# A change to a kernel

A Trainium2 kernel in raw Bass. Each change is traced through the code before it is run; then its result is given, and at the end why.

## The inputs

From the reference program:

~~~python
D_MODEL = 1024
BATCH = 1
SEQ = 512
DEPTH = 1
DIFF_HEADS = 4
DIFF_HD = 64
DIFF_VD = 2 * DIFF_HD
DIFF_W = DIFF_HEADS * DIFF_VD
NSA_HEADS = 8
NSA_KV = 2
NSA_GQ = NSA_HEADS // NSA_KV
NSA_HD = 64
NSA_W = NSA_HEADS * NSA_HD
MIX_W = DIFF_W + NSA_W
CMP_LEN = 32
CMP_STRIDE = 16
CMP_HIDDEN = 256
SLC_BLOCK = 64
SLC_TOPK = 16
WINDOW = 512
Q_BLOCK = 128
SLC_Q_CHUNK = 64
N_BUCKETS = 32
MAX_DISTANCE = 128
N_BIAS_HEADS = DIFF_HEADS + NSA_HEADS
D_FF = -(-8 * D_MODEL // (3 * 256)) * 256
NSA_KV_W = NSA_KV * NSA_HD
N_IN = 3 * DIFF_HEADS * 2 * DIFF_HD + NSA_W + 6 * NSA_KV_W + 3 * NSA_HEADS
NEG = -1e30
EPS = 1e-6
kernel_name = "hymba_diff_nsa_block"
_drawn_inputs = setup_inputs
def setup_inputs(seed: int = 0) -> dict:
    key = jax.random.key(seed)
    ks = jax.random.split(key, 24)
    f32 = jnp.float32
    nrm = lambda k, shape, s: (jax.random.normal(k, shape, f32) * s)
    gain = lambda k, shape: 1.0 + 0.05 * jax.random.normal(k, shape, f32)
    L = DEPTH
    return {
        "x": jax.random.normal(ks[0], (BATCH, SEQ, D_MODEL), f32),
        "norm1": gain(ks[1], (L, D_MODEL)),
        "w_in": nrm(ks[2], (L, D_MODEL, N_IN), D_MODEL ** -0.5),
        "lambda_q1": nrm(ks[3], (L, DIFF_HD), 0.1),
        "lambda_k1": nrm(ks[4], (L, DIFF_HD), 0.1),
        "lambda_q2": nrm(ks[5], (L, DIFF_HD), 0.1),
        "lambda_k2": nrm(ks[6], (L, DIFF_HD), 0.1),
        "diff_subln": gain(ks[7], (L, DIFF_VD)),
        "cmp_pos_k": nrm(ks[8], (L, CMP_LEN, NSA_HD), 0.5),
        "cmp_w1_k": nrm(ks[9], (L, CMP_LEN * NSA_HD, CMP_HIDDEN), (CMP_LEN * NSA_HD) ** -0.5),
        "cmp_w2_k": nrm(ks[10], (L, CMP_HIDDEN, NSA_HD), CMP_HIDDEN ** -0.5),
        "cmp_pos_v": nrm(ks[11], (L, CMP_LEN, NSA_HD), 0.5),
        "cmp_w1_v": nrm(ks[12], (L, CMP_LEN * NSA_HD, CMP_HIDDEN), (CMP_LEN * NSA_HD) ** -0.5),
        "cmp_w2_v": nrm(ks[13], (L, CMP_HIDDEN, NSA_HD), CMP_HIDDEN ** -0.5),
        "nsa_norm": gain(ks[14], (L, NSA_W)),
        "w_out": nrm(ks[15], (L, MIX_W, D_MODEL), MIX_W ** -0.5),
        "norm2": gain(ks[16], (L, D_MODEL)),
        "w_gate": nrm(ks[17], (L, D_MODEL, D_FF), D_MODEL ** -0.5),
        "w_up": nrm(ks[18], (L, D_MODEL, D_FF), D_MODEL ** -0.5),
        "w_down": nrm(ks[19], (L, D_FF, D_MODEL), D_FF ** -0.5),
        "rel_bias": nrm(ks[20], (N_BUCKETS, N_BIAS_HEADS), 0.5),
        "final_norm": gain(ks[21], (D_MODEL,)),
    }
def setup_inputs(seed=0):
    import zlib
    import numpy as np
    out = dict(_drawn_inputs(seed))
    spreads = {}
    factors = {'lambda_q1': 4.361, 'lambda_k1': 3.167, 'lambda_q2': 8.0}
    for name, (base, spread) in spreads.items():
        noise = np.random.default_rng([zlib.crc32(name.encode()), seed]).standard_normal(out[name].shape)
        drawn = base * np.exp(spread * noise) if base else spread * noise
        out[name] = __import__('jax').numpy.asarray(drawn.astype(out[name].dtype))
    for name, factor in factors.items():
        out[name] = (out[name] * factor).astype(out[name].dtype)
    return out
~~~

## The kernel

This version passes the check below. Parts that the changes do not touch are left out, as marked.

~~~python
import math
from contextlib import ExitStack
import numpy as np
import concourse.bass as bass
from concourse import mybir
F32 = mybir.dt.float32
F32R = mybir.dt.float32r
ALU = mybir.AluOpType
ACT = mybir.ActivationFunctionType
AX = mybir.AxisListType
P = 128
D = 1024
T = 512
NT = T // P
KT = D // P
DIFF_HEADS, HD = 4, 64
NSA_HEADS, GROUPS = 8, 2
HEADS_PER_GROUP = NSA_HEADS // GROUPS
NHEADS = DIFF_HEADS + NSA_HEADS
N_BUCKETS, MAX_DISTANCE = 32, 128
CMP_LEN, CMP_STRIDE, CMP_HIDDEN = 32, 16, 256
N_CMP = (T - CMP_LEN) // CMP_STRIDE + 1
NC = 32
D_FF = 2816
FT = D_FF // P
FP = FT // 2
# ... lines 27 to 29 left out
SCALE = HD ** -0.5
# ... lines 31 to 39 left out
E_SLOTS = 4
# ... lines 41 to 92 left out
T1, T3, T2, T4 = range(4)
PRODUCTS = [(A11, ("w", 0, 0), 0), (S3, ("sum", T3), 1), (S1, ("sum", T1), 0), (S2, ("sum", T2), 2),
            (A12, ("w", 1, 0), 0), (S4, ("w", 1, 1), 1), (A22, ("sum", T4), 0)]
N_PROD = len(PRODUCTS)
RUNNING = (3,)
QUARTERS = [[(0, 0, 1)], [(1, 1, -1), (1, 0, 1)], [(1, 1, 1), (0, 1, 1)], [(0, 1, -1), (1, 1, -1), (1, 0, 1)], [(0, 0, 1)],
# ... lines 99 to 104 stand in the diff
N_PAIR = (FT - F0) // 2
UNITS = [(A11, ("w", 0, 0)), (A12, ("w", 1, 0)), (S2, ("sum", T2)), (S3, ("sum", T3)),
         (A22, ("sum", T4)), (S1, ("sum", T1)), (S4, ("w", 1, 1))]
N_UNIT = len(UNITS)
BY_DVE = (0, 2, 4, 6)
X_ORDER = [A11, A12, S2, S3, A22, S1, S4]
# ... lines 111 to 121 left out
def plan_sums():
    todo = []
    for blocks in ((0, 1, 2, 3), (4, 5, 6, 7)):
        for to, begin, add in SUMS:
            todo += [("mixed", to, (b,), begin, add) for b in blocks]
    for to, begin, add in OF_DOWN:
        for g in range(GROUPS_M):
            todo.append(("down", to, (g,), T3, ("w", 0, 0)) if to == T2 and g >= COPIED_T2 else ("down", to, (g,), begin, add))
# ... lines 130 to 132 left out
def plan_chunks():
# ... lines 134 to 145 left out
    chunks += [("down", (n, g)) for n in range(N_PROD) for g in range(GROUPS_M)]
# ... lines 147 to 168 left out
def hymba_block(nc, x, norm1, w_in, lambda_q1, lambda_k1, lambda_q2, lambda_k2, diff_subln,
# ... lines 170 to 182 left out
    in_place = [down_from + GROUPS_M + i for i in range(COPIED_T2, GROUPS_M)] + [down_from + 3 * GROUPS_M + i for i in range(GROUPS_M)]
# ... lines 184 to 260 left out
    for a in range(2):
        first = ended[job_of[("c", a)]]
# ... lines 263 to 297 left out
    def place_of_probs(s):
# ... lines 299 to 305 left out
        first = 6 * P if i == 0 and s < last_free and (s // NT) % 2 else (0, P, 3 * P)[i]
        return 0, first, (i + 1) * P
    def held_by(s):
        which, lo, n = place_of_probs(s)
# ... lines 310 to 328 left out
    with ExitStack() as ctx:
        def sem(name):
            return ctx.enter_context(nc.semaphore(name))
        def sb(name, shape, dt=F32, stack=ctx):
            return stack.enter_context(nc.sbuf_tensor(name, shape, dt))
        ps = [ctx.enter_context(nc.psum_tensor(f"bank{b}", [P, 512], F32)) for b in range(8)]
        PROJ, TURN = ps[0:2], ps[4:6]
# ... lines 336 to 344 left out
        stat = sb("stat", [P, 64])
# ... lines 346 to 363 left out
        with ExitStack() as second_r:
            form_lo_b = sb("form_lo_b", [P, N_PROD, FP - SPLIT_M, HALF], F32R, second_r)
            high0_b = sb("high0_b", [P, FP - SPLIT_M, HALF], F32R, second_r)
# ... lines 367 to 371 left out
        with ExitStack() as attention:
            mix = sb("mix", [P, NT, D], F32, attention)
# ... lines 374 to 380 left out
            E = sb("E", [P, E_SLOTS, 512], F32, attention)
# ... lines 382 to 397 left out
        with ExitStack() as swiglu:
# ... lines 399 to 405 left out
            with ExitStack() as after:
                high1 = sb("high1", [P, FP, HALF], F32R, after)
                xlast = sb("xlast", [P, NT, D], F32, after)
# ... lines 409 to 411 left out
            final_g = sb("final_g", [P, D], F32, swiglu)
            sb("under_gate_n", [P, 2 * T], F32, swiglu)
            gate_n = sb("gate_n", [P, 2, T], F32, swiglu)
# ... lines 415 to 427 left out
        s_ss, s_half, s_dvar = sem("s_ss"), sem("s_half"), sem("s_dvar")
# ... lines 429 to 439 left out
        s_coefs, s_resid = sem("s_coefs"), sem("s_resid")
        s_gn, s_un, s_nb_t, s_nb = sem("s_gn"), sem("s_un"), sem("s_nb_t"), sem("s_nb")
        s_last, s_gx = sem("s_last"), sem("s_gx")
# ... lines 443 to 445 left out
        s_silu, s_prod, s_forms = sem("s_silu"), sem("s_prod"), sem("s_forms")
        s_fhi, s_flo, s_dlo, s_run = sem("s_fhi"), sem("s_flo"), sem("s_dlo"), sem("s_run")
        s_copied, s_added = [sem(f"s_copied{i}") for i in range(4)], [sem(f"s_added{i}") for i in range(4)]
        s_y, s_ya, s_out = sem("s_y"), sem("s_ya"), sem("s_out")
        s_dve = sem("s_dve")
        C_N1, C_N2, C_SUB, C_NSA, C_POS = 0, 8, 16, 17, 21
        N_ROWS = 53
        PAIRS = [(ps[2], ps[3]), (ps[4], ps[5]), (ps[6], ps[7])]
        RING = [ps[3], ps[4], ps[5], ps[2], ps[0], ps[6], ps[7], ps[1]]
        NORM_BANK = ps[2]
        norm_b = first_p = sq
        x_pair = {A11: xa[:, 0], A12: xa[:, 1], S2: xs[:, 0], S3: xs[:, 1], A22: xs[:, 2], S1: xs[:, 3], S4: x7}
        quarter = {A11: (0, 0), A12: (0, 1), A22: (1, 1)}
        x_save = nc.dram_tensor("x_save", (NT, P, D), F32).ap()
        mixed_sums = nc.dram_tensor("mixed_sums", (len(SUMS), 4 * P, (FT - F0) * P), F32).ap()
        def form(a, m0, m1):
            return form_a[:, a, m0:m1, :] if m1 <= SPLIT_M else form_b[:, a, m0 - SPLIT_M:m1 - SPLIT_M, :]
        def form_lo(a, m0, m1):
            return form_lo_a[:, a, m0:m1, :] if m1 <= SPLIT_M else form_lo_b[:, a, m0 - SPLIT_M:m1 - SPLIT_M, :]
        def high(n, m0, m1):
            if n % 2:
                return high1[:, m0:m1, :]
            return high0_a[:, m0:m1, :] if m1 <= SPLIT_M else high0_b[:, m0 - SPLIT_M:m1 - SPLIT_M, :]
# ... lines 469 to 478 left out
        sums = nc.dram_tensor("down_sums", (3, FP, P, 512), F32).ap()
        down0 = index[("down", (0, 0))]
        NORMED = [(2, 1), (3, 1), (0, 0), (1, 0), (0, 1), (1, 1), (2, 0), (3, 0)]
        adds = [(n, rows_, dh, u) for n in range(N_PROD) for rows_, dh, _ in QUARTERS[n] for u in range(2)]
        def added(eng, upto, rows_, dh, u):
            counts = [i + 1 for i, x_ in enumerate(adds) if x_[0] < upto and x_[1:] == (rows_, dh, u)]
            if counts:
                eng.wait_ge(s_resid, counts[-1])
        def taken(eng, n):
            if n == 0 or n in RUNNING:
                eng.wait_ge(s_run, 2 * ((0,) + RUNNING).index(n) + 2)
            else:
                eng.wait_ge(s_resid, max(i + 1 for i, x_ in enumerate(adds) if x_[0] == n))
        def wv_hi(k):
            return w_hi[:, k % SPLIT_SLOTS, :]
        def wv_lo(k):
            return w_lo[:, k % SPLIT_SLOTS, :]
# ... lines 496 to 522 left out
        def chunk_src(k):
            kind, a = chunks[k]
            if kind == "down":
                n, g = a
                return part(PRODUCTS[n][1], g)
# ... lines 528 to 565 left out
        def probs(s):
            which, lo, n = place_of_probs(s)
# ... lines 568 to 713 left out
        def _(pe):
            def three(o, a_hi, a_lo, b_hi, b_lo, first, last):
                nc.tensor.matmul(o, a_hi, b_hi, start=first, stop=False)
                nc.tensor.matmul(o, a_hi, b_lo, start=False, stop=False)
                return nc.tensor.matmul(o, a_lo, b_hi, start=False, stop=last)
# ... lines 719 to 738 left out
            def proj_piece(j, piece):
# ... lines 740 to 764 left out
                elif kind in ("vg", "dv"):
# ... lines 766 to 770 left out
                    for kt in range(2 * (piece % 4), 2 * (piece % 4) + 2):
                        kw = chunks_of(j)[kt // 4]
                        c = (kt % 4) * n
                        mm = three(o, xT_hi[:, kt, t * P:(t + 1) * P], xT_lo[:, kt, t * P:(t + 1) * P],
                                   wv_hi(kw)[:, c:c + n], wv_lo(kw)[:, c:c + n], kt == 0, kt == KT - 1)
                elif kind == "h":
# ... lines 777 to 781 left out
                    for jj in range(2):
# ... lines 783 to 786 left out
                        mm = nc.tensor.matmul(o, both, wv_lo(kw)[:, c:c + CMP_HIDDEN], start=False,
# ... lines 788 to 790 left out
                elif kind == "ht":
                    pe.wait_ge(s_gelu_d, 2)
                    for kv in range(2):
                        for m in range(2):
                            c = (2 * kv + m) * GROUPS * NC
                            mm = nc.tensor.transpose(bank[:, c:c + GROUPS * NC], hid_rows[:, 2 * kv + m, :],
                                                     ident[0:GROUPS * NC, 0:GROUPS * NC])
                elif kind == "hc":
# ... lines 799 to 802 left out
                    for g in range(GROUPS):
                        for m in range(2):
                            mm = nc.tensor.matmul(bank[0:NC, P + g * HD:P + (g + 1) * HD], hid[:, 1, (m * GROUPS + g) * NC:(m * GROUPS + g + 1) * NC],
                                                  w2[:, 1, m, :], start=m == 0, stop=m == 1)
                else:
                    mm = columns(bank, chunks_of(j)[0], piece)
                if piece == PIECES.get(kind, 8) - 1:
                    mm.then_inc(s_job, 1)
# ... lines 811 to 825 left out
            def scores(s):
# ... lines 827 to 832 left out
                if kind == "cmp":
                    for hh in range(NSA_HEADS):
                        o = bank[:, :].rearrange("p (z h n) -> p z h n", z=2, h=NSA_HEADS)[:, :, hh, :]
                        mm = nc.tensor.matmul(o, q_nsa[:, hh, i * P:(i + 1) * P], kc_s[:, :, hh // HEADS_PER_GROUP, :],
                                              start=True, stop=True)
                else:
# ... lines 839 to 847 left out
                    mm = nc.tensor.matmul(bank[:, 0:n], q, k_lo, start=False, stop=True)
                mm.then_inc(s_qk, 1)
            def turn_probs(s):
# ... lines 851 to 860 left out
                for j in range(2 if kind == "cmp" else i + 1):
                    mm = nc.tensor.transpose(TURN[n % 2][:, j * P:(j + 1) * P], E[:, s % E_SLOTS, j * P:(j + 1) * P],
                                             ident[:, :])
                mm.then_inc(s_turn, 1)
            def values(s):
# ... lines 866 to 874 left out
                if kind == "cmp":
                    for g in range(GROUPS):
                        mm = nc.tensor.matmul(bank[:, g * 256:(g + 1) * 256], probs(s)[:, g * P:(g + 1) * P],
                                              vc_bd[:, g, :], start=True, stop=True)
                elif len(units[n]) > 1:
                    for s_ in units[n]:
                        i = slots[s_][3]
                        for j in range(i + 1):
                            v = v_nsa[:, b, j, g * HD:(g + 1) * HD]
                            for half in (0, HD):
                                mm = nc.tensor.matmul(bank[half:half + HD, i * HD:(i + 1) * HD],
                                                      probs(s_)[:, j * P + half:j * P + half + HD], v,
                                                      start=j == 0, stop=j == i)
                else:
                    i = slots[s][3]
                    for j in range(i + 1):
                        v = v_nsa[:, b, j, g * HD:(g + 1) * HD] if kind == "nsa" else v_diff[:, j, h * P:(h + 1) * P]
                        mm = nc.tensor.matmul(bank[:, 0:v.shape[1]], probs(s)[:, j * P:(j + 1) * P], v,
                                              start=j == 0, stop=j == i)
                mm.then_inc(s_pv, 1)
# ... lines 895 to 897 left out
            nc.tensor.matmul(ps[6][0:NHEADS, 0:384], relb[:, :], choice[:, :], start=True, stop=True).then_inc(s_bvec_p, 1)
            pe.wait_ge(s_ident, 16)
            def turn_x(t, kts):
                for kt in kts:
                    mm = nc.tensor.transpose(ps[kt][:, t * P:(t + 1) * P], mix[:, t, kt * P:(kt + 1) * P], ident[:, :])
                    if t == NT - 1:
                        mm.then_inc(s_tp, 1)
            for t in range(NT):
                pe.wait_ge(s_norm, t + 1)
                turn_x(t, range(6))
                if t == 1:
                    pe.wait_ge(s_rows, 16 * 6)
                    nc.tensor.transpose(ps[7][:, 0:N_ROWS], rows[0:N_ROWS, :], ident[0:N_ROWS, 0:N_ROWS]).then_inc(s_cols_t, 1)
# ... lines 911 to 917 left out
            for j, kt, low in BEGIN:
# ... lines 919 to 926 left out
                nc.tensor.matmul(PROJ[j][:, :], wv_hi(j)[:, kt * P:(kt + 1) * P], (xT_lo if low else xT_hi)[:, kt, :],
                                 start=kt == 0 and not low, stop=False)
            for j in range(2):
                pe.wait_ge(s_split, j + 1)
                for kt in range(KT):
                    mm = nc.tensor.matmul(PROJ[j][:, :], wv_lo(j)[:, kt * P:(kt + 1) * P], xT_hi[:, kt, :], start=False,
                                          stop=kt == KT - 1)
                mm.then_inc(s_job, 1)
# ... lines 935 to 967 left out
            for dh in range(2):
                for t in range(NT if dh == 0 else 2):
                    for piece in range(2, 4):
                        proj_piece(job_of[("od", (dh, t))], piece)
            pe.wait_ge(s_evac, job_of[("od", (0, 3))] + 1)
            for i in range(4):
# ... lines 974 to 985 stand in the diff
            pe.wait_ge(s_tlo, KT + 4)
            for kind, bank, t in (("gate", GATE[0], 0), ("up", UP[0], 2)):
                pe.wait_ge(s_evac, job_of[("od", (1, t))] + 1)
                low_done(pe, index[(kind, 0)])
                for kt in range(4):
                    columns(bank, index[(kind, 0)], kt)
# ... lines 992 to 994 left out
            for kind, bank in (("gate", GATE[0]), ("up", UP[0])):
                for kt in range(4, KT):
                    mm = columns_low_last(bank, index[(kind, 0)], kt)
                mm.then_inc(s_chunk, 1)
            for f in range(1, F0):
                for kind, bank, read in (("gate", GATE[f % 2], s_gn), ("up", UP[f % 2], s_un)):
# ... lines 1001 to 1004 left out
                    for kt in range(KT):
                        mm = columns(bank, k, kt)
                    mm.then_inc(s_chunk, 1)
                    if k == index[("gate", 1)]:
                        pe.wait_ge(s_inv, 3 + NT)
                        for t in range(NT):
                            mm = nc.tensor.transpose(NORM_BANK[:, t * P:(t + 1) * P], stat[:, 52 + t:53 + t].to_broadcast([P, P]), ident[:, :])
                        mm.then_inc(s_nb_t, 1)
# ... lines 1013 to 1018 left out
            for p_ in range(N_PAIR):
                for j in range(N_UNIT):
# ... lines 1021 to 1032 left out
                    for z in range(2):
                        o = bank[:, HALF * z:HALF * z + HALF]
                        for kt in range(4):
                            w = slice(2 * P * kt + P * z, 2 * P * kt + P * z + P)
                            nc.tensor.matmul(o, wv_hi(k)[:, w], x_hi(a)[:, kt, :], start=kt == 0, stop=False)
                            nc.tensor.matmul(o, wv_hi(k)[:, w], x_lo(a)[:, kt, :], start=False, stop=False)
                            mm = nc.tensor.matmul(o, wv_lo(k)[:, w], x_hi(a)[:, kt, :], start=False, stop=kt == 3)
                    mm.then_inc(s_chunk, 1)
            unit_taken(pe, N_UNIT * N_PAIR - 5)
            for n in range(N_PROD):
                before = [i for i in range(n) if PRODUCTS[i][2] == PRODUCTS[n][2]]
# ... lines 1044 to 1047 left out
                for g in range(GROUPS_M - LAST_GROUPS if n == N_PROD - 1 else GROUPS_M):
                    product_ready(n, g)
                    for m in range(*tiles_of(g)):
                        for u in range(2):
                            mm = product(n, g, u, m)
                    mm.then_inc(s_chunk, 1)
            n = N_PROD - 1
            for g in range(GROUPS_M - LAST_GROUPS, GROUPS_M):
                product_ready(n, g)
# ... lines 1057 to 1063 stand in the diff
            def weights_hi(k):
                if k >= len(chunks):
                    return
                n = chunk_cols(k)
                raw_landed(act, k)
                place_free(act, k - SPLIT_SLOTS)
                nc.scalar.copy(wv_hi(k)[:, 0:n], raw_at(k)[:, 0:n]).then_inc(s_whi, 1)
            def square(src, junk, col, n):
                if n >= 2:
                    act.wait_ge(s_ss, n - 1)
                nc.scalar.activation(junk, src, ACT.Square, accum_out=stat[:, col:col + 1]).then_inc(s_ss, 1)
            def root(a, b, width, bias=None):
                nc.scalar.activation(stat[:, 32 + a:32 + b], stat[:, a:b], ACT.Sqrt, scale=1.0 / width,
                                     bias=eps[:, 0:1] if bias is None else bias).then_inc(s_root, 1)
            def mixed_root(a, b, n):
                act.wait_ge(s_dvar, n)
                nc.scalar.activation(stat[:, 32 + a:32 + b], stat[:, a:b], ACT.Sqrt).then_inc(s_root, 1)
# ... lines 1081 to 1083 left out
            def evac_hi(j, unit):
# ... lines 1085 to 1091 left out
                half = slice(unit * HD, (unit + 1) * HD)
# ... lines 1093 to 1126 left out
            def exps(s):
# ... lines 1128 to 1133 left out
                if kind == "cmp":
                    nc.scalar.activation(E[:, s % E_SLOTS, 0:n], ps[score_at[s]][:, 0:n], ACT.Exp, scale=-1.0).then_inc(s_exp, 1)
                else:
                    to = ps[score_at[s]] if kind == "diff" and b == 1 else E[:, s % E_SLOTS, :]
                    nc.scalar.activation(to[:, 0:n], ps[score_at[s]][:, 0:n], ACT.Exp, scale=-1.0,
                                         bias=nmax[:, s % 8:s % 8 + 1], accum_out=total).then_inc(s_exp, 1)
            def copy_turned(s):
# ... lines 1141 to 1146 left out
                if held_by(s) is not None:
                    act.wait_ge(s_pv, held_by(s) + 1)
                nc.scalar.copy(probs(s), TURN[n % 2][:, 0:w]).then_inc(s_pt, 1)
            def gather_diff(s):
# ... lines 1151 to 1158 left out
                nc.scalar.activation(bank[:, P:2 * P], bank[:, 0:P], ACT.Square, accum_out=stat[:, c:c + 1]).then_inc(s_odf, 1)
# ... lines 1160 to 1171 left out
            for t in range(NT):
# ... lines 1173 to 1175 left out
                act.wait_ge(s_ss, t + 1)
# ... lines 1177 to 1195 left out
            for s in range(n_steps + 6):
# ... lines 1197 to 1223 left out
                if last_nsa - NT < s - 6 <= last_nsa:
                    t = slots[s - 6][3]
                    act.wait_ge(s_of, of_upto[unit_of[s - 6]])
                    square(mix[:, t, 512:1024], mixT[:, 14 + t % 2, :], t, 4 + t)
                if s == last_nsa + 7:
                    mixed_root(0, 4 + 4 * EARLY_DIFF, 1)
                if s == n_slots + 2:
                    nc.scalar.activation(stat[:, 63:64], stat[:, 62:63], ACT.Sqrt)
# ... lines 1232 to 1237 left out
            def square_out(dh, t):
                act.wait_ge(s_evac, job_of[("od", (dh, t))] + 1)
                square(xres[:, t, dh * 512:(dh + 1) * 512], E[:, t % 2, :], 20 + 4 * dh + t, 8 + 4 * dh + t)
# ... lines 1241 to 1251 left out
            act.wait_ge(s_half, 1)
            root(20, 24, D)
            act.wait_ge(s_nb_t, 1)
            nc.scalar.copy(norm_b[:, :], NORM_BANK[:, :]).then_inc(s_nb, 1)
            act.wait_ge(s_evac, n_jobs)
            act.dma_start(x_save.rearrange("t p n -> p t n"), xres[:, :, :]).then_inc(s_saved, 16)
            def form_high(n, g):
                m0, m1 = tiles_of(g)
                nc.scalar.copy(high(n, m0, m1), form(PRODUCTS[n][0], m0, m1)).then_inc(s_fhi, 1)
            def first_high(m):
                act.wait_ge(s_prod, 2 * m + 1)
                nc.scalar.copy(high(0, m, m + 1), form(A11, m, m + 1)).then_inc(s_fhi, 1)
# ... lines 1264 to 1275 left out
            for f in range(F0):
                weights_hi(index[("gate", f)] + SPLIT_SLOTS)
                act.wait_ge(s_gn, f + 1)
                nc.scalar.activation(gate_n[:, f % 2, :], gate_n[:, f % 2, :], ACT.Silu).then_inc(s_silu, 1)
# ... lines 1280 to 1284 left out
            def silu_half(half, n):
                act.wait_ge(s_units, n)
                nc.scalar.activation(gate_n[:, half, :], gate_n[:, half, :], ACT.Silu).then_inc(s_silu, 1)
# ... lines 1288 to 1300 left out
                        silu_half(0, (N_UNIT - 1) * p_ + 1)
                    if j == 5:
                        silu_half(1, (N_UNIT - 1) * p_ + 4)
            first_high(FP - 1)
            nc.scalar.activation(stat[:, 63:64], stat[:, 62:63], ACT.Sqrt)
            def square_last(n):
# ... lines 1307 to 1316 stand in the diff
                    weights_hi(index[("down", (n, g))] + SPLIT_SLOTS)
                    if n < N_PROD - 1:
                        if n == 0 and g == 0:
                            act.wait_ge(s_forms, FP)
                            act.dma_start(final_g[:, :], final_norm.partition_broadcast(P)).then_inc(s_final_g, 16)
                        form_high(n + 1, g)
                    if n == 1 and g == 1:
                        for u in range(2):
                            added(act, 1, 0, 0, u)
                            nc.scalar.copy(run[:, u, :], PAIRS[0][u][:, :]).then_inc(s_run, 1)
                    if g == 1 and n in (4, 5, 6):
                        for i in (2 * (n - 4), 2 * (n - 4) + 1):
# ... lines 1329 to 1337 stand in the diff
                                 scale=stat[:, 59:60]).then_inc(s_ya, 1)
            act.wait_ge(s_ya, 1)
            act.dma_start(out[0, T - P:T, 512:1024], xlast[:, NT - 1, 512:1024]).then_inc(s_out, 16)
        @block.vector
        def _(dve):
            chain = [0]
            def link(ins):
                chain[0] += 1
                ins.then_inc(s_dve, 1)
                dve.wait_ge(s_dve, chain[0])
            inverted = [0]
            def invert(a, b):
                inverted[0] += 1
                dve.wait_ge(s_root, inverted[0])
                nc.vector.reciprocal(stat[:, 32 + a:32 + b], stat[:, 32 + a:32 + b]).then_inc(s_inv, 1)
                dve.wait_ge(s_inv, inverted[0])
            def lambda_products():
                dve.wait_ge(s_lamin, 16 * 4)
                for n in range(2):
                    ins = nc.vector.tensor_tensor_reduce(out=lam_in[:, 2 * n, :], in0=lam_in[:, 2 * n, :],
                                                         in1=lam_in[:, 2 * n + 1, :], scale=1.0, scalar=0.0, op0=ALU.mult,
                                                         op1=ALU.add, accum_out=lam[:, n:n + 1])
                ins.then_inc(s_lamdot, 1)
            def lambda_value():
                dve.wait_ge(s_lamexp, 1)
                link(nc.vector.tensor_tensor(lam[:, 5:6], lam[:, 3:4], lam[:, 2:3], ALU.subtract))
                link(nc.vector.tensor_scalar(lam[:, 6:7], lam[:, 5:6], -LAMBDA_INIT, None, ALU.add))
            def mean_squares(h0, h1):
                a, b = 4 * h0, 4 * h1
                dve.wait_ge(s_odf, b)
                if h0 == 0:
                    share = dsum[:, a:b]
                    link(nc.vector.scalar_tensor_tensor(out=share, in0=share, scalar=EPS, in1=share, op0=ALU.mult, op1=ALU.mult))
# ... lines 1371 to 1373 left out
                nc.vector.scalar_tensor_tensor(out=stat[:, 4 + a:4 + b], in0=stat[:, 4 + a:4 + b], scalar=1.0 / P,
                                               in1=share, op0=ALU.mult, op1=ALU.add).then_inc(s_dvar, 1)
            def scale_diff(h):
                for t in range(NT):
                    m = mix[:, t, h * P:(h + 1) * P]
                    ins = nc.vector.tensor_scalar(m, m, stat[:, 36 + 4 * h + t:37 + 4 * h + t], None, ALU.mult)
                ins.then_inc(s_scaled, 1)
            def split_lo(n, kt, bank, gain):
                dve.wait_ge(s_thi, n + 1)
                nc.vector.scalar_tensor_tensor(out=xT_lo[:, kt, :], in0=bank[:, :], scalar=cols[:, gain:gain + 1],
                                               in1=xT_hi[:, kt, :].bitcast(F32),
                                               op0=ALU.mult, op1=ALU.subtract).then_inc(s_tlo, 1)
            def evac(j, unit):
# ... lines 1387 to 1389 left out
                half = slice(unit * HD, (unit + 1) * HD)
                if kind == "c":
# ... lines 1392 to 1394 left out
                    for par in range(2):
# ... lines 1396 to 1398 left out
                        ins = nc.vector.tensor_tensor(z[par * HD:(par + 1) * HD, :, unit, 0:N_CMP], src,
                                                      pos.unsqueeze(2).to_broadcast([HD, 16, N_CMP]), ALU.add)
                elif kind == "vg":
                    for t in (2 * a, 2 * a + 1):
                        nc.vector.tensor_copy(gates[:, t, :], ps[2 + t][:, 2 * P:V_COLS])
                        ins = nc.vector.tensor_copy(v_nsa[:, :, t, :], ps[2 + t][:, 0:2 * P].rearrange("p (b n) -> p b n", b=2))
                elif kind == "dv":
                    pair, tt = a
                    ins = nc.vector.tensor_copy(v_diff[:, 2 * tt:2 * tt + 2, 2 * P * pair:2 * P * (pair + 1)],
                                                bank[:, :].rearrange("p (t n) -> p t n", t=2))
                elif kind == "h":
                    high, low = (bank[z * GROUPS * NC:(z + 1) * GROUPS * NC, 0:CMP_HIDDEN].rearrange("p (m n) -> p m n", m=2)
                                 for z in range(2))
                    z = hid_rows[:, 2 * a:2 * a + 2, :]
                    link(nc.vector.tensor_copy(z, low))
                    ins = nc.vector.tensor_tensor(z, high, z, ALU.add)
                elif kind == "ht":
                    ins = nc.vector.tensor_scalar(hid, bank[:, 0:4 * GROUPS * NC].rearrange("p (v n) -> p v n", v=2), 0.5, None,
                                                  ALU.mult)
                elif kind == "hc":
                    dve.wait_ge(s_kchi, 1)
                    k_hi, k_lo = (kc_s[:, z, :, :].rearrange("p g n -> p (g n)") for z in range(2))
                    link(nc.vector.tensor_tensor(k_lo[0:HD, :], bank[0:HD, 0:GROUPS * NC], k_hi[0:HD, :].bitcast(F32), ALU.subtract))
                    nc.vector.tensor_copy(k_hi[HD:P, :], k_hi[0:HD, :])
                    nc.vector.tensor_copy(k_lo[HD:P, :], k_lo[0:HD, :])
                    for g in range(GROUPS):
                        for hh in range(HEADS_PER_GROUP):
                            ins = nc.vector.tensor_copy(vc_bd[hh * NC:(hh + 1) * NC, g, hh * HD:(hh + 1) * HD],
                                                        bank[0:NC, P + g * HD:P + (g + 1) * HD])
                elif kind == "mt":
                    dve.wait_ge(s_mthi, mt_order.index(a) + 1)
                    gain = C_NSA + a - 4 if a >= 4 else C_SUB
                    ins = nc.vector.scalar_tensor_tensor(out=mix_lo(a), in0=bank[:, :], scalar=cols[:, gain:gain + 1],
                                                         in1=mix_hi(a).bitcast(F32), op0=ALU.mult, op1=ALU.subtract)
                elif kind == "og":
# ... lines 1434 to 1436 left out
                    ins = nc.vector.scalar_tensor_tensor(out=z, in0=bank[:, :], scalar=stat[:, 32 + t:33 + t], in1=z,
                                                         op0=ALU.mult, op1=ALU.add)
                elif kind == "od":
                    dh, t = a
                    z = xres[:, t, dh * 512:(dh + 1) * 512]
                    ins = nc.vector.tensor_tensor(z, z, bank[:, :], ALU.add)
                elif kind in ("q", "dq"):
                    dve.wait_ge(s_hi, hi_before[j] + unit + 1)
                    q = q_nsa[:, 2 * a + unit, :] if kind == "q" else q_diff[:, a % 2, unit, :]
                    ins = nc.vector.scalar_tensor_tensor(out=q[HD:P, :], in0=bank[half, :], scalar=-SCALE,
                                                         in1=q[0:HD, :].bitcast(F32), op0=ALU.mult, op1=ALU.subtract)
                elif kind == "dk":
                    dve.wait_ge(s_hi, hi_before[j] + unit + 1)
                    hi, lo = (k_diff[half, a % 2, z, unit, :] for z in range(2))
                    ins = nc.vector.tensor_tensor(lo, bank[half, :], hi.bitcast(F32), ALU.subtract)
                else:
                    hi, lo = (k_nsa[:, z, 2 * (a == "kw") + unit, :] for z in range(2))
                    dve.wait_ge(s_hi, hi_before[j] + 2 * unit + 2)
                    for rows_ in (slice(0, HD), slice(HD, P)):
                        ins = nc.vector.tensor_tensor(lo[rows_, :], bank[half, :], hi[rows_, :].bitcast(F32), ALU.subtract)
                if unit == DVE_UNITS.get(kind, 1) - 1:
                    ins.then_inc(s_evac, 1)
            def gelu_product(n):
                dve.wait_ge(s_gelu_a, n + 1)
                nc.vector.scalar_tensor_tensor(out=(gelu_rows, hid_rows)[n], in0=gelu_rows, scalar=1.0, in1=hid_rows,
                                               op0=ALU.add, op1=ALU.mult).then_inc(s_gelu_d, 1)
            def weights_high(k):
# ... lines 1464 to 1466 left out
                nc.vector.tensor_copy(wv_hi(k)[:, 0:n], raw_at(k)[:, 0:n]).then_inc(s_whi1, 1)
# ... lines 1468 to 1476 left out
            def add_bias(s):
# ... lines 1478 to 1493 left out
                nc.vector.tensor_tensor_reduce(out=bank[:, 0:n], in0=bank[:, 0:n],
                                               in1=bias[:, m % BIAS_SLOTS, 512 - n:512], scale=1.0, scalar=3.0e38,
                                               op0=ALU.add, op1=ALU.min, accum_out=nmax[:, s % 8:s % 8 + 1]).then_inc(s_add, 1)
            def weigh(s):
# ... lines 1498 to 1509 left out
                if kind == "nsa" and i == NT - 1:
# ... lines 1511 to 1513 left out
                    for t in range(NT):
                        z = slice(s - NT + 1 + t, s - NT + 2 + t)
                        ins = nc.vector.tensor_scalar(coef[:, z], ssum[:, z], gates[:, t, c:c + 1], None, ALU.mult)
# ... lines 1517 to 1526 left out
            def gather(s):
# ... lines 1528 to 1533 left out
                if kind == "nsa":
# ... lines 1535 to 1537 left out
                    first = b == 0 and h < late_head
                    if first and len(units[n]) > 1:
                        z = bank[:, 0:NT * HD].rearrange("p (t n) -> p t n", t=NT)
                        c = coef[:, s - NT + 1:s + 1].unsqueeze(2).to_broadcast([P, NT, HD])
                        ins = nc.vector.tensor_tensor(mix[:, :, 512 + h * HD:512 + (h + 1) * HD], z, c, ALU.mult)
# ... lines 1543 to 1639 left out
            def sum_halves():
                nc.vector.tensor_tensor(stat[:, 20:24], stat[:, 20:24], stat[:, 24:28], ALU.add).then_inc(s_half, 1)
            dve.wait_ge(s_ss, 16)
# ... lines 1643 to 1645 left out
            def split_down(k):
# ... lines 1647 to 1650 left out
                nc.vector.tensor_tensor(wv_lo(k)[:, 0:n], raw_at(k)[:, 0:n],
                                        wv_hi(k)[:, 0:n].bitcast(F32), ALU.subtract).then_inc(s_dlo, 1)
# ... lines 1653 to 1656 left out
            def add_quarter(n):
                pair = PAIRS[PRODUCTS[n][2]]
                if n in RUNNING:
                    at_ = 2 * RUNNING.index(n)
                    for u in range(2):
                        dve.wait_ge(s_run, at_ + u + 1)
                        nc.vector.tensor_tensor(run[:, u, :], run[:, u, :], pair[u][:, :], ALU.add).then_inc(s_run, 1)
                for rows_, dh, sign in QUARTERS[n]:
                    dve.wait_ge(s_back[(rows_, dh)], 16)
                    for u in range(2):
# ... lines 1667 to 1672 left out
                        nc.vector.tensor_tensor(z, z, what, ALU.add if sign > 0 else ALU.subtract).then_inc(s_resid, 1)
            early, late_ = slice(0, HALF), slice(HALF, T)
            def normal_columns(kt):
                x_ = x_full[:, kt, :]
                link(nc.vector.tensor_tensor(x_, xT_hi[:, kt, :].bitcast(F32), xT_lo[:, kt, :].bitcast(F32), ALU.add))
                nc.vector.tensor_tensor(x_, x_, NORM_BANK[:, :], ALU.mult).then_inc(s_xfull, 1)
# ... lines 1679 to 1689 left out
            def swiglu_tile(f):
# ... lines 1691 to 1695 left out
                if f % 2 == 0:
                    nc.vector.tensor_tensor(form(A11, *one)[:, 0, :], gate_n[:, 0, early], up_n[:, 0, early], ALU.mult)
                    nc.vector.tensor_tensor(a21, gate_n[:, 0, late_], a21, ALU.mult).then_inc(s_prod, 1)
                else:
                    a11, a12, a22, s1, s2, s3, s4 = (form(a, *one)[:, 0, :] for a in (A11, A12, A22, S1, S2, S3, S4))
                    nc.vector.tensor_tensor(a22, gate_n[:, 1, late_], up_n[:, 1, late_], ALU.mult)
                    nc.vector.tensor_tensor(a12, gate_n[:, 1, early], up_n[:, 1, early], ALU.mult).then_inc(s_prod, 1)
# ... lines 1703 to 1706 left out
                    nc.vector.tensor_tensor(s4, a12, s2, ALU.add).then_inc(s_forms, 1)
# ... lines 1708 to 1712 left out
            for f in range(F0):
# ... lines 1714 to 1716 left out
                nc.vector.tensor_tensor(gate_n[:, f % 2, :], GATE[f % 2][:, :], norm_b[:, :], ALU.mult).then_inc(s_gn, 1)
# ... lines 1718 to 1725 left out
                nc.vector.tensor_tensor(up_n[:, f % 2, :], UP[f % 2][:, :], norm_b[:, :], ALU.mult).then_inc(s_un, 1)
# ... lines 1727 to 1730 left out
            def pair_products(p_):
# ... lines 1732 to 1736 left out
                nc.vector.tensor_tensor(a11, gate_n[:, 0, early], up_n[:, 0, early], ALU.mult).then_inc(s_prod, 1)
                nc.vector.tensor_tensor(a12, gate_n[:, 0, late_], up_n[:, 0, late_], ALU.mult)
                nc.vector.tensor_tensor(a22, gate_n[:, 1, late_], up_n[:, 1, late_], ALU.mult)
                nc.vector.tensor_tensor(a21, gate_n[:, 1, early], a21, ALU.mult).then_inc(s_prod, 1)
            def pair_forms(p_):
# ... lines 1742 to 1745 left out
                link(nc.vector.tensor_tensor(s1, a21, a22, ALU.subtract))
                nc.vector.tensor_tensor(s3, a11, a21, ALU.subtract)
                link(nc.vector.tensor_tensor(s2, s1, a11, ALU.subtract))
                nc.vector.tensor_tensor(s4, a12, s2, ALU.add).then_inc(s_forms, 1)
# ... lines 1750 to 1753 left out
            gate_e, gate_l, up_e, up_l = gate_n[:, 0, :], gate_n[:, 1, :], up_n[:, 0, :], up_n[:, 1, :]
            for p_ in range(N_PAIR):
                for j in range(N_UNIT):
# ... lines 1757 to 1763 left out
                    elif j == 1:
                        dve.wait_ge(s_first, p_ + 1)
                        dve.wait_ge(s_prod, F0 + 2 * p_)
                        nc.vector.tensor_tensor(gate_e, first_p[:, :], z, ALU.add).then_inc(s_units, 1)
                    elif j == 2:
                        nc.vector.tensor_tensor(up_e, first_p[:, :], z, ALU.add).then_inc(s_units, 1)
                    elif j == 3:
                        dve.wait_ge(s_forms, F0 // 2 + p_)
                        nc.vector.tensor_tensor(up_l, up_e, z, ALU.add).then_inc(s_units, 1)
                    elif j == 4:
                        nc.vector.tensor_tensor(gate_l, up_l, z, ALU.add).then_inc(s_units, 1)
# ... lines 1775 to 1777 left out
                    elif j == 6:
                        nc.vector.tensor_tensor(up_e, up_e, z, ALU.add).then_inc(s_units, 1)
# ... lines 1780 to 1787 left out
            def final_scale(t, n):
                dve.wait_ge(s_gx, n)
                nc.vector.tensor_scalar(xlast[:, t, :], xlast[:, t, :], stat[:, 56 + t:57 + t], None, ALU.mult).then_inc(s_y, 1)
            for n in range(N_PROD):
                for g in range(GROUPS_M):
# ... lines 1793 to 1795 left out
                    if n < N_PROD - 1:
                        dve.wait_ge(s_fhi, FP + GROUPS_M * n + g + 1)
                        form_low(n + 1, *tiles_of(g))
                    if n == 5 and g == 3:
                        dve.wait_ge(s_ss, 20)
                        nc.vector.tensor_scalar(stat[:, 20:24], stat[:, 20:24], 1.0 / D, EPS, ALU.mult, ALU.add).then_inc(s_half, 1)
                    if n == N_PROD - 1 and g in (2, 3):
                        t = g - 2
                        invert(24 + t, 25 + t)
                        final_scale(t, 5 + t)
            n = N_PROD - 1
# ... lines 1807 to 1816 stand in the diff
                if u == 0:
                    dve.wait_ge(s_gx, 1)
                    ahead = xlast[:, t, 512:1024]
                    ins = nc.vector.tensor_scalar(ahead, ahead, stat[:, 56 + t:57 + t], None, ALU.mult)
                ins.then_inc(s_y, 1)
_INS = ["x", "norm1", "w_in", "lambda_q1", "lambda_k1", "lambda_q2", "lambda_k2", "diff_subln",
        "cmp_pos_k", "cmp_w1_k", "cmp_w2_k", "cmp_pos_v", "cmp_w1_v", "cmp_w2_v", "nsa_norm",
        "w_out", "norm2", "w_gate", "w_up", "w_down", "rel_bias", "final_norm"]
def kernel(**inputs):
# ... lines 1826 to 1837 left out
    args.append(nc.dram_tensor("out_0_dram", (1, T, D), F32, kind="ExternalOutput").ap())
# ... lines 1839 to 1841 left out
~~~

## The check

Each version is built for the chip and then run in the instruction-level simulator with its race detector on. The run must end, and the outputs must be finite and agree with the reference within bounds. A version can fail by a data race, a semaphore race, a deadlock, NaN or inf, wrong values, a read of memory that it has not written, or a refusal by the build. The simulator fills memory that was never written with NaN and refuses most reads of bytes that still belong to an earlier tile.

## Change 1, to the kernel above

~~~diff
--- before.py
+++ after.py
@@ -99,6 +99,7 @@
             [(0, 1, 1)], [(1, 0, 1)]]
 GROUPS_M = 6
 LAST_GROUPS = 3
+LAST_TILES = 2
 SPLIT_M = 7
 F0 = 6
 KEYS_DONE = 36
@@ -974,12 +975,12 @@
                 turn_residual(i)
             for t in range(2, NT):
                 proj_job(job_of[("od", (1, t))])
-            def product(n, g, u, m):
+            def product(n, g, u, m, lo=0, hi=512):
                 k = index[("down", (n, g))]
                 c = 512 * (m - tiles_of(g)[0])
                 z = slice(u * P, (u + 1) * P)
-                return three(PAIRS[PRODUCTS[n][2]][u][:, :], high(n, m, m + 1)[:, 0, z], form_lo(PRODUCTS[n][0], m, m + 1)[:, 0, z],
-                             wv_hi(k)[:, c:c + 512], wv_lo(k)[:, c:c + 512], m == 0, m == FP - 1)
+                return three(PAIRS[PRODUCTS[n][2]][u][:, lo:hi], high(n, m, m + 1)[:, 0, z], form_lo(PRODUCTS[n][0], m, m + 1)[:, 0, z],
+                             wv_hi(k)[:, c + lo:c + hi], wv_lo(k)[:, c + lo:c + hi], m == 0, m == FP - 1 and hi == 512)
             def product_ready(n, g):
                 low_done(pe, index[("down", (n, g))])
                 pe.wait_ge(s_flo, tiles_of(g)[1] if n == 0 else FP + GROUPS_M * (n - 1) + g + 1)
@@ -1057,7 +1058,13 @@
             for u in range(2):
                 for g in range(GROUPS_M - LAST_GROUPS, GROUPS_M):
                     for m in range(*tiles_of(g)):
-                        mm = product(n, g, u, m)
+                        if u == 0 or m < FP - LAST_TILES:
+                            mm = product(n, g, u, m)
+                if u == 0:
+                    mm.then_inc(s_last, 1)
+            for lo in (0, 256):
+                for m in range(FP - LAST_TILES, FP):
+                    mm = product(n, GROUPS_M - 1, 1, m, lo, lo + 256)
                 mm.then_inc(s_last, 1)
         @block.scalar
         def _(act):
@@ -1307,10 +1314,15 @@
                 t, dh = NORMED[n]
                 added(act, N_PROD, t // 2, dh, t % 2)
                 square(xlast[:, t, dh * 512:(dh + 1) * 512], gate_n[:, n % 2, :], (20 if n < 4 else 24) + t, 16 + n)
+            def square_tail():
+                for i in range(2):
+                    c = slice(256 * i, 256 * i + 256)
+                    act.wait_ge(s_resid, len(adds) + i)
+                    square(xlast[:, NT - 1, c], gate_n[:, 1, c], (28, 24 + NT - 1)[i], 23 + i)
             def root_last(n):
                 t, _ = NORMED[n]
-                act.wait_ge(s_half, 2)
-                act.wait_ge(s_ss, 16 + n + 1)
+                act.wait_ge(s_half, 2 if n < 7 else 3)
+                act.wait_ge(s_ss, 16 + n + (1 if n < 7 else 2))
                 root(24 + t, 25 + t, D, bias=stat[:, 20 + t:21 + t])
             for n in range(N_PROD):
                 for g in range(GROUPS_M):
@@ -1329,9 +1341,10 @@
                             square_last(i)
                             if n == 6:
                                 root_last(i)
-            for i in (6, 7):
-                square_last(i)
-                root_last(i)
+            square_last(6)
+            root_last(6)
+            square_tail()
+            root_last(7)
             act.wait_ge(s_gx, 4)
             act.wait_ge(s_inv, 7 + NT)
             nc.scalar.activation(xlast[:, NT - 1, 512:1024], xlast[:, NT - 1, 512:1024], ACT.Copy,
@@ -1807,10 +1820,16 @@
             dve.wait_ge(s_final_g, 16)
             for u in range(2):
                 t = 2 + u
-                dve.wait_ge(s_last, u + 1)
                 added(dve, n, 1, 0, u)
                 z = xlast[:, t, 0:512]
-                nc.vector.tensor_tensor(z, z, PAIRS[PRODUCTS[n][2]][u][:, :], ALU.add).then_inc(s_resid, 1)
+                for lo in ((0,), (0, 256))[u]:
+                    c = slice(lo, lo + (512, 256)[u])
+                    dve.wait_ge(s_last, u + 1 + (lo > 0))
+                    nc.vector.tensor_tensor(xlast[:, t, c], xlast[:, t, c], PAIRS[PRODUCTS[n][2]][u][:, c], ALU.add).then_inc(s_resid, 1)
+                if u == 1:
+                    dve.wait_ge(s_ss, 24)
+                    nc.vector.scalar_tensor_tensor(out=stat[:, 23:24], in0=stat[:, 28:29], scalar=1.0 / D, in1=stat[:, 23:24],
+                                                   op0=ALU.mult, op1=ALU.add).then_inc(s_half, 1)
                 invert(24 + t, 25 + t)
                 ins = nc.vector.scalar_tensor_tensor(out=z, in0=z, scalar=stat[:, 56 + t:57 + t], in1=final_g[:, 0:512],
                                                      op0=ALU.mult, op1=ALU.mult)
~~~

### Trace

1. The diff, hunk by hunk.
- Constant `LAST_TILES = 2`.
- `product` gains `lo, hi`: it slices the PSUM output and the weight columns, and `stop` now also needs `hi == 512`.
- PE tail: for u = 1 the last two tiles are held back and run in two column halves. `s_last` is incremented once for u = 0 and once per half.
- ACT: `square_tail` (stat columns 28 and 27, junk `gate_n[:, 1, c]`, `s_ss`), and new thresholds in `root_last(7)` on `s_half` and `s_ss`.
- ACT: the loop over (6, 7) becomes explicit calls.
- DVE tail: u = 1 adds two halves, then folds stat 28 into stat 23 and increments `s_half`.

2. Do the held-back tiles index the right chunk? FP = 22/2 = 11, so m = 9 and 10, both called with g = 5. The body of `tiles_of` is left out. `form(a, m0, m1)` takes a group wholly from one side of SPLIT_M = 7, and `form_high` passes whole groups, so a border lies at 7. If a 1024-column chunk holds two tiles, as the other chunk kinds suggest, 11 tiles in 6 groups means five pairs and one single. Four tiles above 7 are then two pairs, (7,9) and (9,11). So tiles_of(5) = (9, 11), c = 0 and 512, and the halves read columns c+0:c+256 and c+256:c+512. All in range.

3. Accumulation. For u = 1 tiles 0 to 8 run over 512 columns; `start` is true only at m = 0, on the earlier full-width write. The halves have m = 9 and 10, so no later `start` clears the bank's bits, and each half adds where bits are set. For lo = 0 hi is 256, so `stop` stays false; it is true at m = 10, hi = 512. The Trainium skill's PSUM page says that on hardware the stop flag has no observable effect and that hardware allows a synchronised read of a partial sum. Each column gets all 11 tiles, so the values are complete.

4. `s_last` by hand. u = 0 ends: 1. In the u = 1 pass there is no increment. lo = 0: 2; lo = 256: 3. DVE waits `u + 1 + (lo > 0)`: 1, then 2, then 3. Each wait matches its producer.

5. `s_resid`. PRODUCTS[6] has the quarter (1, 0), so the final adds are its two entries. The DVE's u = 0 add brings the count to len(adds) − 1, which `square_last(6)` with (t = 2, dh = 0) needs. The u = 1 halves bring it to len(adds) and len(adds) + 1, the waits of `square_tail` for i = 0 and 1. One engine makes these increments. Closed.

6. `s_ss`. `square_last(6)` passes n = 22 and takes it to 23. Tail 0 passes 23, waits for 22 and makes 24; tail 1 passes 24, waits for 23 and makes 25. `root_last(7)` waits 16 + 7 + 2 = 25; `root_last(6)` waits 23. The DVE's wait for 24 means stat 28 is written. Junk: tail 0 overwrites gate_n half 1 after `square_last(5)`, whose completion is 22. Tail 1 uses other columns.

7. Can the new waits cycle? DVE order: add u = 0, invert for t = 2, scale, add half 0, add half 1, wait `s_ss` 24, fold, invert for t = 3. ACT order: square 6, root 6, tail 0, tail 1, root 7. Tail 0 needs half 0, tail 1 needs half 1, root 7 needs the fold. Each prerequisite is earlier on the other engine. PE waits for neither in this tail. No cycle.

8. Stat arithmetic. NORMED[1] = (3, 1) puts the dh = 1 sum of t = 3 in column 23, which the n = 5 step turned into sum/D + EPS. The fold adds column 28 / D; `root(27, 28, D, bias=stat[:, 23:24])` adds column 27 / D. Together that is the whole row. `s_half` goes 1, 2, 3, with root 7 waiting for 3. The fold's read of 23 after the earlier DVE write is ordered through ACT's roots (wait `s_half` 2, then `s_root`, waited for in `invert`). Column 28 is otherwise unused in the printed lines. The `z` scaling follows `invert`, which follows root 7 and hence both squares.

9. Operands: the adds have one PSUM input and one SBUF input in each half, fp32 to SBUF, legal for the DVE. The fold works on SBUF [P, 1] columns with a float scalar. The 256-column matmul matches the width of the `HALF` products.

10. Now PE beside DVE on the bank. PRODUCTS[6][2] is 0 and PAIRS[0] is `(ps[2], ps[3])`, so u = 1 accumulates in ps[3], one 2 KiB bank on all 128 partitions. After lo = 0, `mm.then_inc(s_last, 1)` makes 2. The DVE, waiting for 2, issues `PAIRS[...][u][:, c]` with c = 0:256: a read of ps[3] on all four quadrants. Meanwhile PE continues with lo = 256: two tiles of three matmuls, six writes into `PAIRS[...][1][:, 256:512]`, the same ps[3], all four quadrants. Does anything hold PE until the DVE read ends, or the read until the writes end?

11. Between the `s_last` increment and the next `product` the printed PE lines have no wait: the loop `for lo in (0, 256)` calls `product` directly, and `product` holds only `three`. The DVE waits for 3 only before its second add. So the first read and the six writes are unordered. The bytes are disjoint, but the Trainium skill's PSUM page says the conflict goes by bank and quadrant: a TensorE write with a VectorE access of disjoint columns of one bank raises the collision error, and readers get wrong data.

12. Could timing separate them? A 256-column DVE read from PSUM takes about a quarter of a microsecond or more. Six matmuls of 256 columns take at least 6 × 107 ns at the fast clock. If the DVE has finished its u = 0 work it starts as soon as 2 arrives and overlaps. If u = 0's scaling delays it, the overlap could be missed in one run, yet nothing orders it. Before the change PE made its one increment for u = 1 after all writes, so the full-bank read came after; the half split removes that.

13. Weighing. Indexing, counts, normalisation and wait order hold. What remains is the DVE reading ps[3] columns 0:256 while PE writes columns 256:512 of the same bank with no semaphore between. Forecast: the run is stopped by a PSUM bank conflict. The residual doubt is whether the detector counts disjoint columns of a bank as a conflict.

Verdict before the run: it fails with a data race (chance of passing: 27 in 100).

### Result

The version failed with a data race.

~~~text
PsumBankConflict: PSUM bank conflict (core 0): DVE READ(bank3) and the earlier PE WRITE(bank3) both use PSUM bank 3, partitions 0-31, and nothing orders them: the earlier instruction is PE instruction #3950 and engine DVE is only synchronized with PE instructions through #3944.
Prior Instruction I-5803 :  PE Matmult out=[dt.float32@bank3_set+256:[[512, 128], [1, 256]]] in=[dt.float32r@w_hi_set+4128:[[4480, 128], [1, 256]], dt.float32r@form_lo_b_set+7040:[[7168, 128], [1, 128]]] start_tensor_calc=False stop_tensor_calc=True tile_size=(128, 128) tile_position=(0, 0)  update:S[s_last]++1
Current Instruction I-9083 : DVE TensorTensor wait:S[s_last]>=2 out=[dt.float32@xlast_set+3072:[[4096, 128], [1, 256]]] in=[dt.float32@xlast_set+3072:[[4096, 128], [1, 256]], dt.float32@bank3_set:[[512, 128], [1, 256]]] op=AluOpType.add  update:S[s_resid]++1
~~~

## Trying a fix

Steps 10 and 11 found this. The DVE add (I-9083), released by `s_last` >= 2, reads bank 3, while PE #3950 (I-5803), which makes the third increment, writes its columns from 256 on; the DVE is synchronized only through #3944. The two column halves need separate banks.

~~~diff
--- before.py
+++ after.py
@@ -977,9 +977,12 @@
                 proj_job(job_of[("od", (1, t))])
             def product(n, g, u, m, lo=0, hi=512):
+                if n == N_PROD - 1 and u == 1 and hi - lo == 512:
+                    product(n, g, u, m, 0, 256)
+                    return product(n, g, u, m, 256, 512)
                 k = index[("down", (n, g))]
                 c = 512 * (m - tiles_of(g)[0])
                 z = slice(u * P, (u + 1) * P)
-                return three(PAIRS[PRODUCTS[n][2]][u][:, lo:hi], high(n, m, m + 1)[:, 0, z], form_lo(PRODUCTS[n][0], m, m + 1)[:, 0, z],
-                             wv_hi(k)[:, c + lo:c + hi], wv_lo(k)[:, c + lo:c + hi], m == 0, m == FP - 1 and hi == 512)
+                return three(PAIRS[2 if lo else PRODUCTS[n][2]][u][:, lo:hi], high(n, m, m + 1)[:, 0, z], form_lo(PRODUCTS[n][0], m, m + 1)[:, 0, z],
+                             wv_hi(k)[:, c + lo:c + hi], wv_lo(k)[:, c + lo:c + hi], m == 0, m == FP - 1)
             def product_ready(n, g):
                 low_done(pe, index[("down", (n, g))])
@@ -1047,4 +1050,6 @@
                 if n == 3:
                     unit_taken(pe, N_UNIT * N_PAIR - 1)
+                if n == N_PROD - 1:
+                    taken(pe, n - 2)
                 for g in range(GROUPS_M - LAST_GROUPS if n == N_PROD - 1 else GROUPS_M):
                     product_ready(n, g)
@@ -1826,5 +1831,5 @@
                     c = slice(lo, lo + (512, 256)[u])
                     dve.wait_ge(s_last, u + 1 + (lo > 0))
-                    nc.vector.tensor_tensor(xlast[:, t, c], xlast[:, t, c], PAIRS[PRODUCTS[n][2]][u][:, c], ALU.add).then_inc(s_resid, 1)
+                    nc.vector.tensor_tensor(xlast[:, t, c], xlast[:, t, c], PAIRS[2 if lo else PRODUCTS[n][2]][u][:, c], ALU.add).then_inc(s_resid, 1)
                 if u == 1:
                     dve.wait_ge(s_ss, 24)
~~~

From tile 0 on, the last product's u = 1 columns 256:512 accumulate in ps[7], so the DVE reads ps[3] only after its last write. Each bank gets its own start and stop. Pair 2 last served product 3; `taken(pe, 4)` follows the DVE's reads of it. Semaphore counts stay as traced. The risks are a left-out later user of ps[7] and a fault in the new normalisation that the conflict hid; both look small. Chance of passing: 85 in 100.

The patched version passed the check.

The run confirms that the conflict is gone, and the check found no second fault behind it; the patched version was not run on a chip. The patch cures the fault. With both halves in `ps[3]`, a PE wait for the first add before the `lo = 256` matmuls would order the read and those writes, but they could then not overlap. The patch gives up full-width matmuls for u = 1: tiles 0 to 8 of the last product now take six each instead of three. That `taken(pe, n - 2)` covers every earlier use of `ps[7]` rests on left-out lines; no run tested that wait alone.

## Why change 1 failed

The deciding rule is the Trainium skill's PSUM page: two engines conflict by bank and quadrant, disjoint columns included. Before the change PE made its one `s_last` increment for u = 1 after all its writes to that bank, so the DVE read came after them.

A chip would be harmed where the accesses overlap: `PSUM_COLLISION`, status 1004 and wrong data read, by the same page. Not run on a chip.

The trace in hindsight. The forecast was right. Steps 10 and 11 decided it, and they hold. Step 2 rested on the left-out `tiles_of`. The message fits it: I-5803 reads `form_lo_b` at 7040, which is 6 × 1024 + 3 × 256 + 128, so tile 10 with u = 1. The doubt in step 13, whether disjoint columns of one bank count, is settled: they do. The timing in step 12 is a likely estimate only, not run. The patched version leaves the counts of steps 4 to 7 as they were, and it passed.

To carry over. When a change splits one PSUM bank's result by columns so that VectorE or ScalarE can start on the first part early, check that TensorE writes nothing more to that bank and quadrant before the read is over.
